# Modulated two-stream network with feed-forward, windowed attention and long-convolution layers

A Trainium2 kernel in raw Bass, and a series of changes to it. Each change is traced through the code, then its result is given.

The SP queue streams weight units into a three-slot `raw` buffer; ScalarE and VectorE split each unit into `whi` and `wlo`, six slots each, and TensorE forms each `product` from three matmuls into PSUM. Beside the feed-forward turns VectorE works through modulation jobs: each job takes eight steps, a multiply and then multiply-adds, over the blocks of `wm`, and TensorE sums the result over partitions. The Pool queue refills `wm` load by load (loads 1 and 3 go to `wm_alt`), and the first four loads are consumed directly by TensorE in `ahead`. All order between engines comes from counting semaphores, among them `wm_landed` and `alt_landed` for arrivals, `wm_used` and `gemv` for reads that are done, and `hi_done`, `lo_done` and `pe_done` for the weight ring.

## The inputs

The reference program's inputs, by name, type and shape:

~~~text
x: float32 [1, 256, 1024]
c: float32 [1, 1024]
ctx: float32 [1, 256, 1024]
c_ctx: float32 [1024]
w_mod: float32 [2, 1024, 9216]
b_mod: float32 [2, 9216]
norm_g: float32 [2, 6, 1024]
ffn_w_gate: float32 [2, 2, 1024, 2816]
ffn_w_up: float32 [2, 2, 1024, 2816]
ffn_w_down: float32 [2, 2, 2816, 1024]
ab_w_in: float32 [1, 1024, 3072]
na_rpb: float32 [1, 8, 15, 31]
sc_conv_w: float32 [1, 3, 512]
ab_w_out: float32 [1, 1024, 1024]
hy_w_in: float32 [1, 1024, 3072]
hy_short_w: float32 [1, 3, 3072]
hy_f_w1: float32 [1, 33, 64]
hy_f_b1: float32 [1, 64]
hy_f_w2: float32 [1, 64, 64]
hy_f_b2: float32 [1, 64]
hy_f_w3: float32 [1, 64, 64]
hy_f_b3: float32 [1, 64]
hy_f_w4: float32 [1, 64, 2048]
hy_sin_freq: float32 [1, 64]
hy_bias: float32 [1, 1024]
hy_w_out: float32 [1, 1024, 1024]
~~~

## The kernel

This version passes the check below. Parts that the changes do not touch are left out, as marked.

~~~python
import math
from contextlib import ExitStack
import numpy as np
import concourse.bass as bass
from concourse import mybir
F32 = mybir.dt.float32
F32R = mybir.dt.float32r
ACT = mybir.ActivationFunctionType
ALU = mybir.AluOpType
AX = mybir.AxisListType
P = 128
D = 1024
T = 256
KT = D // P
DFF = 2816
FT = DFF // P
FH = FT // 2
HEADS = 8
DH = 64
GRID_W = 64
ROWS = T // GRID_W
KH, KW = 8, 16
EPS = 1e-6
HY_EMB = 33
HY_FFN = 64
NEG = -1e30
RING = 6
RAW = 3
UNIT = 1024
PER_FFN = 3 * FT
U_CD = PER_FFN
U_AB = U_CD + FT
U_ABO = U_AB + 24
U_F2 = U_ABO + 8
U_HY = U_F2 + 2 * PER_FFN
U_HYO = U_HY + 24
U_F4 = U_HYO + 8
UNITS = U_F4 + PER_FFN
FFN_OF = [(0, 0), (0, 1), (1, 0), (1, 1)]
U_FFN = [0, U_F2, U_F2 + PER_FFN, U_F4]
PAIR0 = [0, 2 * FT, 3 * FT, 4 * FT]
ACT0 = [0, 2 * FT, 3 * FT, 4 * FT]
LOOPS = [{1: 6, 6: 10}, {1: 10}, {1: 5, 6: 8}, {1: 10}]
LAT, CTX = 0, 1
DUAL = 5
PASSES = [(0, b, h, s) for b in range(DUAL) for h in range(2) for s in (LAT, CTX)] \
    + [(l, b, h, LAT) for l, b0 in ((0, DUAL), (1, 0)) for b in range(b0, 9) for h in range(2)]
LOADS = [(l, b, h) for l in range(2) for b in range(9) for h in range(2)]
AHEAD = 4
T_AHEAD = 2 * AHEAD
DUAL_TURNS = 2 * DUAL - AHEAD
WIDE = 2 * FH
JOB_T = [T_AHEAD, T_AHEAD + WIDE, T_AHEAD + WIDE + FH, len(PASSES)]
JOB_L = [AHEAD, JOB_T[1] - 2 * DUAL, JOB_T[2] - 2 * DUAL, len(LOADS)]
JOB_TURNS = [FH, FH, JOB_T[3] - JOB_T[2], 0]
POST, PRE = "post", "pre"
NORMS = [(PRE, 0, LAT, 0, 0, 1), (PRE, 0, CTX, 0, 0, 1),
# ... lines 58 to 64 left out
NTH = [sum(n[0] == NORMS[q][0] for n in NORMS[:q]) for q in range(len(NORMS))]
NORM_UNIT = {2: PER_FFN, 4: U_AB, 6: U_F2, 8: U_FFN[2], 10: U_HY, 12: U_F4, 14: UNITS}
S_NORM = 0
S_CONV = S_NORM + 96
S_SHORT = S_CONV + 12
S_BIAS = S_SHORT + 72
S_COLS = S_BIAS + 8
def first_pass(layer, block, stream):
    return PASSES.index((layer, block, 0, stream))
def pass_step(layer, block):
    return 2 if layer == 0 and block < DUAL else 1
def turns_of(f):
    i = 0
    while i < FH:
        end = LOOPS[f].get(i)
        yield i, end
        i = end or i + 1
def mod_column(layer, block, stream, m):
    return 4 * PASSES.index((layer, block, m // 4, stream)) + m % 4
def mod_count(layer, block, stream):
    t = PASSES.index((layer, block, 1, stream))
    return t // 2 + 1 if t < T_AHEAD else AHEAD + sum(t >= t0 for t0 in JOB_T[:3])
def program(nc, wstream, wmod, cjob, cvec_in, bmod, small, x_in, ctx_in, rpb, mask_in, ident_in, turn_in, zfeat, fw1, fw2,
            fw3, fw4, fcols, window_in, dft_in, out):
    with ExitStack() as ctx:
        def sb(name, shape, dt=F32):
            return ctx.enter_context(nc.sbuf_tensor(name, shape, dt))
        def ps(name, shape):
            return ctx.enter_context(nc.psum_tensor(name, shape, F32))
        def sem(name):
            return ctx.enter_context(nc.semaphore(name))
# ... lines 96 to 140 left out
        act_ctx = take(FT, T)
        wm_alt = act_ctx[:, 0:16, :].rearrange("p a b -> p (a b)").rearrange("p (k n) -> p k n", n=512)
        at[0] = KT * T
        bias = take(4, 2, T)
# ... lines 145 to 179 left out
        def region(i):
            return gu[:, i % 2, 0:T]
        def acc_tile(m):
            return acc[:, m // 2, (m % 2) * T:(m % 2) * T + T]
        def scaled(q):
            return sq if q == 1 else z
        def spectrum_bank(i):
            return [gu[:, 0, :], gu[:, 1, :], job_p[:, :]][i % 3]
        def scores(i):
            return [gu[:, 0, :], gu[:, 1, :], job_p[:, :], mean_p[:, :]][i % 4]
        landed = [sem(f"unit_landed{i}") for i in range(RAW)]
        hi_done, lo_done, pe_done = sem("hi_done"), sem("lo_done"), sem("pe_done")
        wm_landed = [sem("wm_landed0"), sem("wm_landed1")]
        gemv, colsum, mod_ready = sem("gemv_step"), sem("colsum_done"), sem("mod_ready")
        const_in, x_landed, ctx_landed, bias_in = sem("const_in"), sem("x_landed"), sem("ctx_landed"), [sem(f"bias_in{i}") for i in range(4)]
        filt_in, dft_landed = sem("filt_in"), sem("dft_landed")
        made = sem("constants_made")
        c_landed = sem("c_landed")
        alt_landed = [sem("wm_alt_landed0"), sem("wm_alt_landed1")]
        wm_used, row_out, cols_done = sem("wm_used"), sem("row_out"), sem("cols_done")
        lat_pair, y_copied = sem("latent_pair_done"), sem("y_copied")
        cs_ready = sem("cs_ready")
# ... lines 202 to 205 left out
        proj_out, conv_step = sem("proj_out"), sem("conv_step")
        s_done, s_max, p_exp, p_norm = sem("s_done"), sem("s_max"), sem("p_exp"), sem("p_norm")
        soft_step = sem("soft_step")
        pt_done, pt_out, pv_done = sem("pt_done"), sem("pt_out"), sem("pv_done")
        masked = sem("masked")
        m_half, m_ready = sem("m_hi_done"), sem("m_ready")
        hy_act, hy_step, u_ready = sem("hy_act"), sem("hy_step"), sem("u_ready")
        fp, fa, fd = sem("filter_pe"), sem("filter_act"), sem("filter_dve")
        tr_done, un_out, uf_done, yf_step = sem("tr_done"), sem("un_out"), sem("uf_done"), sem("yf_step")
        inv_done, inv_step = sem("inv_done"), sem("inv_step")
        stored = sem("stored")
        X = [x_lat, x_ctx]
        block = ctx.enter_context(nc.Block())
        @block.sync
        def _(sp):
            def load(u, phase):
                sp.dma_start(raw[:, phase % RAW, :],
                             wstream[u] if isinstance(u, int) else
                             wstream[bass.ds(u, 1)].rearrange("a p n -> p (a n)")).then_inc(landed[phase % RAW], 16)
            sp.dma_start(cvec[:, :, :], cvec_in).then_inc(c_landed, 16)
            sp.dma_start(x_lat[:, :, :], x_in).then_inc(x_landed, 16)
            sp.dma_start(cs[:, :], cjob).then_inc(const_in, 16)
            sp.dma_start(sm[:, :], small).then_inc(const_in, 16)
            sp.dma_start(bm[:, :], bmod).then_inc(const_in, 16)
            sp.dma_start(ident[:, :], ident_in).then_inc(const_in, 16)
            sp.dma_start(turn[:, :], turn_in).then_inc(const_in, 16)
            sp.dma_start(mask[:, :], mask_in).then_inc(const_in, 16)
            sp.wait_ge(wm_landed[0], 16)
            sp.dma_start(x_ctx, ctx_in).then_inc(ctx_landed, 16)
            sp.wait_ge(wm_landed[0], 32)
            for u in range(RAW):
                load(u, u)
            for u in range(RAW, RING):
                sp.wait_ge(lo_done, u - RAW + 1)
                load(u, u)
            turns = UNITS // RING
            with sp.Fori(1, turns) as i:
                for k in range(RING):
                    sp.wait_ge(lo_done, i * RING + (k - RAW + 1))
                    load(i * RING + k, k)
            for u in range(turns * RING, UNITS):
                sp.wait_ge(lo_done, u - RAW + 1)
                load(u, u)
            sp.wait_ge(x_upd, 4 * 7)
            sp.dma_start(out, x_lat[:, :, :]).then_inc(stored, 16)
            sp.wait_ge(stored, 16)
        @block.gpsimd
        def _(pool):
            def load_job(l, used=None, count=None, dst=wm, sems=wm_landed):
                for half in range(2):
                    if used is not None:
                        pool.wait_ge(used, count(half))
                    src = wmod[l] if isinstance(l, int) else wmod[bass.ds(l, 1)].rearrange("a p k n -> p (a k) n")
                    pool.dma_start(dst[:, 4 * half:4 * half + 4, :],
                                   src[:, 4 * half:4 * half + 4, :]).then_inc(sems[half], 16)
            def steps_before(l):
                return lambda half: l * 8 + (12 + 4 * half)
            def load_bias(h):
                if h >= 4:
                    pool.wait_ge(p_exp, 2 * (h - 4) + 2)
                for r in range(ROWS):
                    src = bass.AP(rpb.tensor, rpb.offset + (h * 15 + 7 - r) * 127,
                                  [[1, GRID_W], [127, ROWS], [1, GRID_W]])
                    q0 = (r % 2) * GRID_W
                    dst = bias[q0:q0 + GRID_W, h % 4, r // 2, :].rearrange("p (y k) -> p y k", y=ROWS)
                    pool.dma_start(dst, src).then_inc(bias_in[h % 4], 16)
            def mask_bias(h):
                pool.wait_ge(bias_in[h % 4], 64 * (h // 4 + 1))
                v = bias[:, h % 4, :, :].rearrange("p t (y k) -> p (t y) k", y=ROWS)
                nc.gpsimd.tensor_tensor(v, v, mask[:, :].unsqueeze(1).to_broadcast([P, 2 * ROWS, GRID_W]),
                                        ALU.add).then_inc(masked, 1)
            load_job(0)
            load_job(1, dst=wm_alt, sems=alt_landed)
            load_job(2, wm_used, lambda half: 1 + half)
            load_job(3, wm_used, lambda half: 3 + half, wm_alt, alt_landed)
            load_job(AHEAD, wm_used, lambda half: 5 + half)
            with pool.Fori(1, DUAL_TURNS) as i:
                load_job(i + AHEAD, gemv, lambda half: i * 16 + (4 * half - 4))
            with pool.Fori(AHEAD + DUAL_TURNS, JOB_L[1] + 1) as l:
                load_job(l, gemv, steps_before(l))
            pool.wait_ge(const_in, 16 * 6)
            pool.wait_ge(pe_done, U_AB)
            for h in range(4):
                load_bias(h)
            for h in range(4):
                mask_bias(h)
            for h in range(4, HEADS):
                load_bias(h)
                mask_bias(h)
            pool.wait_ge(x_upd, 4 * 3)
            pool.dma_start(zf[0:HY_EMB, :], zfeat).then_inc(filt_in, 16)
            pool.dma_start(fw[0:HY_EMB, 0:64], fw1).then_inc(filt_in, 16)
            pool.dma_start(fw[0:HY_FFN, 64:128], fw2).then_inc(filt_in, 16)
            pool.dma_start(fw[0:HY_FFN, 128:192], fw3).then_inc(filt_in, 16)
            pool.dma_start(fc[0:HY_FFN, :], fcols).then_inc(filt_in, 16)
            pool.dma_start(dft, dft_in).then_inc(dft_landed, 16)
            pool.dma_start(w4[0:HY_FFN, :], fw4).then_inc(filt_in, 16)
            pool.dma_start(window, window_in).then_inc(filt_in, 16)
            with pool.Fori(JOB_L[1] + 1, len(LOADS)) as l:
                load_job(l, gemv, steps_before(l))
        @block.scalar
        def _(a):
            def split_hi(u, phase, first=False):
                turn = u * 16 if isinstance(u, int) else None
                if isinstance(u, int):
# ... lines 311 to 316 left out
                nc.scalar.activation(whi[:, phase % RING, :], raw[:, phase % RAW, :], ACT.Copy).then_inc(hi_done, 1)
            def split(u):
                if u.base < UNITS or u.i is not None:
                    if u.i is None and u.base >= UNITS:
                        return
                    split_hi(u if u.i is not None else u.base, u.base)
            def squares(q):
# ... lines 324 to 332 left out
                for c in range(4):
                    if kind == PRE and q > 1:
                        a.wait_ge(x_upd, 4 * NTH[q - 1] + c + 1)
                    src = acc[:, c, :] if kind == POST else X[stream][:, 2 * c:2 * c + 2, :]
                    dst = sq[:, 2 * c:2 * c + 2, :]
                    if kind == POST:
                        dst = dst.rearrange("p a b -> p (a b)")
                    nc.scalar.activation(dst, src, ACT.Square).then_inc(sq_done, 1)
            def roots(q):
                a.wait_ge(sum_done, q + 1)
                if q:
                    a.wait_ge(rstd_done, q)
                nc.scalar.activation(root[:, :], mean_p[:, 0:T], ACT.Sqrt, bias=eps[:, 0:1]).then_inc(root_done, 1)
            def h_his(q, chunks=range(4)):
                p = NTH[q]
                stream = NORMS[q][2]
                for c in chunks:
                    a.wait_ge(hf_done, 8 * p + 2 * c + 2)
                    nc.scalar.activation(h_hi[stream][:, 2 * c:2 * c + 2, :], scaled(q)[:, 2 * c:2 * c + 2, :],
                                         ACT.Copy).then_inc(hh_done, 1)
            def gate_silu(n, s):
                nc.scalar.activation(gated[:, s, :], gu[:, s, 0:T], ACT.Silu).then_inc(silu_done, 1)
            def act_his(n, s):
                a.wait_ge(act_mul, n + 1)
                nc.scalar.activation(act_hi[:, s, :], act[:, s, :], ACT.Copy).then_inc(act_hi_done, 1)
            def ffn_turn(u, n, both=False, ft=None, between={}):
                for k in range(6):
                    s = (k // 2) % 2
                    if k in (1, 3):
                        if both:
                            a.wait_ge(lat_pair, ft + (s + 1))
                            gate_silu(n + 2 * s, 0)
                            act_his(n + 2 * s, s)
                            a.wait_ge(pe_done, at_unit(u, k + 1))
                            gate_silu(n + (2 * s + 1), 1)
                        else:
                            a.wait_ge(pe_done, at_unit(u, k + 1))
                            gate_silu(n + s, s)
                            act_his(n + s, s)
                    split(u.plus(k + RING))
                    if k in between:
                        between[k]()
            def ffn(f, peeled={}):
                for i, end in turns_of(f):
                    if end is None:
                        ffn_turn(Unit(U_FFN[f] + 6 * i), PAIR0[f] + 2 * i, between=peeled.get(i, {}))
                    else:
                        with a.Fori(i, end) as j:
                            ffn_turn(Unit(U_FFN[f], j), j * 2 + PAIR0[f])
            def row(l):
                a.wait_ge(wm_used, 2 * l + 2)
                if l:
                    a.wait_ge(cols_done, l)
                nc.scalar.activation(row_sb[0:2, :], [job_p, gu[:, 0, :]][l % 2][0:2, :], ACT.Copy).then_inc(row_out, 1)
            def batch_rows(b):
                a.wait_ge(colsum, JOB_T[b + 1] - T_AHEAD)
                a.wait_ge(cols_done, AHEAD + b)
                nc.scalar.activation(row_sb[:, :], job_p[0:WIDE, :], ACT.Copy).then_inc(row_out, 1)
            a.wait_ge(c_landed, 16)
# ... lines 392 to 415 left out
            def context_his(ft, s, u):
                a.wait_ge(pe_done, at_unit(u, -1))
                src = act_ctx[:, ft, :] if isinstance(ft, int) else act_ctx[:, bass.ds(ft, 1), :].rearrange("p a b -> p (a b)")
                nc.scalar.activation(act_hi[:, s, :], src, ACT.Copy).then_inc(act_hi_done, 1)
            a.wait_ge(act_mul, 2 * FT)
            context_his(0, 0, Unit(U_CD))
# ... lines 422 to 425 left out
            for ft in range(RING):
                split(Unit(U_CD + ft + RING))
                context_his(ft + 2, ft % 2, Unit(U_CD + ft + 2))
                if ft == 2:
# ... lines 430 to 471 left out
            def exps(h):
                for t in range(2):
                    i = 2 * h + t
                    a.wait_ge(s_max, i + 1)
                    if h >= 2:
                        a.wait_ge(pt_done, i - 3)
                    nc.scalar.activation(prob[:, i % 4, :], scores(i), ACT.Exp, bias=stats[:, i % 4, 1:2],
                                         accum_out=stats[:, i % 4, 2:3]).then_inc(p_exp, 1)
# ... lines 480 to 506 left out
            def sine(l):
                a.wait_ge(fd, FD_SIN[l])
                nc.scalar.activation(hid[0:HY_FFN, :], sin_r[0:HY_FFN, :], ACT.Sin).then_inc(fa, 1)
# ... lines 510 to 532 left out
            for idx in range(24):
# ... lines 534 to 537 left out
                nc.scalar.activation(conv[:, idx % 4, :], region(idx), ACT.Copy,
                                     scale=sm[:, S_SHORT + 24 + j:S_SHORT + 25 + j]).then_inc(hy_act, 1)
                split(Unit(U_HY + idx + RING))
                if idx in (TR_AT[0] + 1, TR_AT[1] + 1):
                    g = (TR_AT[0] + 1, TR_AT[1] + 1).index(idx)
# ... lines 543 to 548 left out
            for c in range(8):
                a.wait_ge(pe_done, U_HYO + c + 1)
                split(Unit(U_HYO + c + RING))
            squares(12)
            roots(12)
# ... lines 554 to 560 left out
        def _(v):
            def split(u):
                if u.i is None and u.base >= UNITS:
                    return
                v.wait_ge(hi_done, at_unit(u, 1))
                nc.vector.tensor_tensor(wlo[:, u.base % RING, :], raw[:, u.base % RAW, :],
                                        whi[:, u.base % RING, :].bitcast(F32), ALU.subtract).then_inc(lo_done, 1)
            def job_ops(t, row_, landed_, kts):
                for kt in kts:
                    if kt in (0, 4) and landed_ is not None:
                        v.wait_ge(wm_landed[kt // 4], landed_)
                    fixed = isinstance(t, int)
                    if not (fixed and t == T_AHEAD and kt == 0):
                        v.wait_ge(gemv, t * 8 + (kt - 8 * T_AHEAD))
                    c = cs[:, t * 8 + kt:t * 8 + kt + 1] if fixed else cs[:, bass.ds(t * 8 + kt, 1)]
                    if kt == 7:
                        if not (fixed and t == T_AHEAD):
                            v.wait_ge(colsum, t - T_AHEAD)
                        nc.vector.tensor_copy(hot[:, :], one_in[:, row_:row_ + WIDE] if isinstance(row_, int)
                                              else one_in[:, bass.ds(row_, WIDE)])
                    dst = total if kt == 7 else part
                    if kt == 0:
                        ins = nc.vector.tensor_scalar(dst[:, :], wm[:, kt, :], c, None, ALU.mult)
                    else:
                        ins = nc.vector.scalar_tensor_tensor(out=dst[:, :], in0=wm[:, kt, :], scalar=c,
                                                             in1=part[:, :], op0=ALU.mult, op1=ALU.add)
                    ins.then_inc(gemv, 1)
            def ahead_out(l):
                v.wait_ge(cols_done, l + 1)
                v.wait_ge(const_in, 16 * 6)
                nc.vector.tensor_tensor(mod[:, 8 * l:8 * l + 8].rearrange("p (s i) -> p s i", s=2),
                                        gu[:, 1, 0:8].rearrange("p (i s) -> p s i", s=2),
                                        bm[:, 8 * l:8 * l + 8].rearrange("p (s i) -> p s i", s=2),
                                        ALU.add).then_inc(mod_ready, 1)
            def batch_out(b):
                t, n = JOB_T[b], JOB_T[b + 1] - JOB_T[b]
                v.wait_ge(cols_done, AHEAD + b + 1)
                nc.vector.tensor_tensor(mod[:, 4 * t:4 * (t + n)].rearrange("p (t i) -> p t i", i=4),
                                        job_p[:, 0:4 * n].rearrange("p (i t) -> p t i", i=4),
                                        bm[:, 4 * t:4 * (t + n)].rearrange("p (t i) -> p t i", i=4),
                                        ALU.add).then_inc(mod_ready, 1)
# ... lines 602 to 612 left out
            def norm_scale(q):
# ... lines 614 to 621 left out
                for c in range(4):
                    dst = scaled(q)[:, 2 * c:2 * c + 2, :]
                    src = X[stream][:, 2 * c:2 * c + 2, :]
                    if q == 2:
                        src = dst
                        v.wait_ge(y_copied, c + 1)
                    elif kind == POST:
                        src = acc[:, c, :].rearrange("p (a b) -> p a b", a=2)
                    nc.vector.tensor_tensor(dst, src, rstd[:, :].unsqueeze(1).to_broadcast([P, 2, T]),
                                            ALU.mult).then_inc(z_done, 1)
            def post(q):
# ... lines 633 to 643 left out
            def pre(q):
                v.wait_ge(x_upd, 4 * NTH[q - 1] + 4)
                norm_coef(q)
                norm_scale(q)
                pre_rest(q)
            def pre_rest(q):
# ... lines 650 to 653 left out
                def affine(c):
                    v.wait_ge(z_done, 4 * q + c + 1)
                    for m in (2 * c, 2 * c + 1):
                        col = mod_column(layer, shift, stream, m)
                        nc.vector.tensor_scalar(z[:, m, :], z[:, m, :], coef[:, q, m:m + 1], mod[:, col:col + 1],
                                                ALU.mult, ALU.add).then_inc(hf_done, 1)
                def rest(c):
                    v.wait_ge(hf_done, 8 * p + 2 * c + 2)
                    v.wait_ge(hh_done, 4 * p + c + 1)
                    nc.vector.tensor_tensor(h_lo[stream][:, 2 * c:2 * c + 2, :], z[:, 2 * c:2 * c + 2, :],
                                            h_hi[stream][:, 2 * c:2 * c + 2, :].bitcast(F32), ALU.subtract).then_inc(h_ready, 1)
                affine(0)
                affine(1)
                rest(0)
                affine(2)
                rest(1)
                affine(3)
                rest(2)
                rest(3)
            def gate_up(n, s, dst):
                v.wait_ge(silu_done, n + 1)
                nc.vector.tensor_tensor(dst, gated[:, s, :], gu[:, s, T:2 * T], ALU.mult).then_inc(act_mul, 1)
            def act_los(n, na, s):
                v.wait_ge(act_hi_done, na + 1)
                v.wait_ge(act_mul, n + 1)
                nc.vector.tensor_tensor(act_lo[:, s, :], act[:, s, :], act_hi[:, s, :].bitcast(F32),
                                        ALU.subtract).then_inc(act_lo_done, 1)
            def ffn_turn(u, n, na, job, between={}):
                def ops(*kts):
                    if job is not None:
                        job_ops(*job, kts)
                for k in range(6):
                    s = (k // 2) % 2
                    if k in (0, 2):
                        ops(2 * k, 2 * k + 1)
                    if k in (1, 3):
                        gate_up(n + s, s, act[:, s, :])
                        ops(2 * k)
                        act_los(n + s, na + s, s)
                        ops(2 * k + 1)
                    if k == 3:
                        split(u.plus(2 + RING))
                    if k != 2:
                        split(u.plus(k + RING))
                    if k in between:
                        between[k]()
            def ffn(f, peeled={}):
                n0, a0, t0, l0, jobs = PAIR0[f], ACT0[f], JOB_T[f], JOB_L[f], JOB_TURNS[f]
                def job(i):
                    return (i + t0, i, i * 16 + 16 * (l0 - 1))
                for i, end in turns_of(f):
                    if end is None:
                        ffn_turn(Unit(U_FFN[f] + 6 * i), n0 + 2 * i, a0 + 2 * i, job(i) if i < jobs else None,
                                 peeled.get(i, {}))
                    else:
                        with v.Fori(i, end) as j:
                            ffn_turn(Unit(U_FFN[f], j), j * 2 + n0, j * 2 + a0, job(j) if i < jobs else None)
            def both_turn(u, n, ft, i, dual):
                t, r = i * 2 + T_AHEAD, i * 2
                if dual:
                    at_a, at_b = i * 16 + 16 * (AHEAD - 1), None
                else:
                    at_a = i * 32 + 16 * (AHEAD + DUAL_TURNS - 2 * DUAL_TURNS - 1)
                    at_b = at_a + 16
                plan = {0: (0, 1, 2, 3), 1: (4, 5, 6, 7), 2: (8, 9, 10, 11), 3: (12, 13, 14), 4: (15,)}
                def op(x):
                    if x < 8:
                        job_ops(t, r, at_a, (x,))
                    else:
                        job_ops(t + 1, r + 1, at_b, (x - 8,))
                for k in range(6):
                    s = (k // 2) % 2
                    ops = plan.get(k, ())
                    if k in (1, 3):
                        gate_up(n + 2 * s, 0, act[:, s, :])
                        for x in ops[:2]:
                            op(x)
                        act_los(n + 2 * s, ft + s, s)
                        for x in ops[2:]:
                            op(x)
                        dst = act_ctx[:, ft + s, :] if isinstance(ft, int) \
                            else act_ctx[:, bass.ds(ft + s, 1), :].rearrange("p a b -> p (a b)")
                        gate_up(n + (2 * s + 1), 1, dst)
                    else:
                        for x in ops:
                            op(x)
                    split(u.plus(k + RING))
            nc.vector.memset(mean_mat[:, :], 1.0 / D).then_inc(made, 1)
            nc.vector.memset(one_in[:, :], 0.0).then_inc(made, 1)
            nc.vector.memset(eps[:, :], EPS).then_inc(made, 1)
            v.wait_ge(made, 2)
# ... lines 745 to 748 left out
            norm_scale(1)
            for l in range(AHEAD):
                ahead_out(l)
            norm_coef(0)
            norm_coef(1)
            split(Unit(0))
            pre_rest(0)
            split(Unit(1))
            pre_rest(1)
            for u in range(2, RING):
                split(Unit(u))
            v.wait_ge(made, 4)
            v.wait_ge(cs_ready, 2)
            for i, end in turns_of(0):
                if end is None:
                    both_turn(Unit(6 * i), 4 * i, 2 * i, i, i < DUAL_TURNS)
                else:
                    with v.Fori(i, end) as j:
                        both_turn(Unit(0, j), j * 4, j * 2, j, i < DUAL_TURNS)
            def context_los(ft, s):
                v.wait_ge(act_hi_done, ft + (FT + 1))
                src = act_ctx[:, ft, :] if isinstance(ft, int) else act_ctx[:, bass.ds(ft, 1), :].rearrange("p a b -> p (a b)")
                nc.vector.tensor_tensor(act_lo[:, s, :], src, act_hi[:, s, :].bitcast(F32),
                                        ALU.subtract).then_inc(act_lo_done, 1)
            v.wait_ge(act_mul, 2 * FT)
# ... lines 774 to 780 left out
            for ft in range(RING):
                split(Unit(U_CD + ft + RING))
                context_los(ft + 2, ft % 2)
                if ft == 0:
# ... lines 785 to 787 left out
            with v.Fori(1, FT // RING) as i:
                for k in range(RING):
                    split(Unit(U_CD + k + RING, i))
                    context_los(i * RING + (k + 2), k % 2)
            for ft in range(FT // RING * RING, FT):
                split(Unit(U_CD + ft + RING))
                if ft + 2 < FT:
                    context_los(ft + 2, ft % 2)
# ... lines 796 to 810 left out
            for idx in range(24):
                split(Unit(U_AB + idx + RING))
                if idx == 0:
                    post(4)
# ... lines 815 to 831 left out
            def soft_of(i):
                return soft_base[i]
# ... lines 834 to 845 left out
            def pair_out(pair):
                v.wait_ge(pv_done, 2 * pair + 2)
                o = acc[:, 2 + pair % 2, 0:T]
                nc.vector.tensor_copy(m_hi[:, pair, :], o).then_inc(m_half, 1)
                v.wait_ge(m_half, 4 + pair + 1)
                nc.vector.tensor_tensor(m_lo[:, pair, :], o, m_hi[:, pair, :].bitcast(F32),
                                        ALU.subtract).then_inc(m_ready, 1)
# ... lines 853 to 866 left out
            for c in range(8):
                split(Unit(U_ABO + c + RING))
            post(6)
            pre(7)
# ... lines 871 to 875 left out
            def step(ins):
                ins.then_inc(fd, 1)
                count[0] += 1
            def settle():
                v.wait_ge(fd, count[0])
            TWO_PI = 2 * math.pi
            c1 = 6.28125
# ... lines 883 to 885 left out
            H = slice(0, HY_FFN)
# ... lines 887 to 902 left out
            def filter_sums(i):
# ... lines 904 to 914 left out
                step(nc.vector.scalar_tensor_tensor(out=m_f[:, th, cols], in0=m_f[:, th, cols], scalar=-2.0,
                                                    in1=p_f[:, th, cols], op0=ALU.mult, op1=ALU.add))
                assert count[0] == FD_SUM[i]
            ffn(2, peeled=at_steps([BATCH_AT] + FILTER_AT, [lambda: batch_out(2)]
                                   + [lambda l=l: sine_argument(l) for l in range(3)]
                                   + [lambda i=i: filter_sums(i) for i in range(4)]))
            post(10)
            pre(11)
# ... lines 923 to 957 left out
            def prod_tmp(i):
                return wm[:, 2 * i:2 * i + 2, :]
            for idx in range(24):
                taps(idx)
                split(Unit(U_HY + idx + RING))
                if idx == 0:
                    v.wait_ge(fd, count[0])
                if idx in (13, 21):
                    spectrum_product((13, 21).index(idx))
# ... lines 967 to 978 left out
            for c in range(8):
                split(Unit(U_HYO + c + RING))
            post(12)
            pre(13)
# ... lines 983 to 985 left out
        def _(pe):
            def product(out_, w_hi, w_lo, x_hi, x_lo, start, stop):
                nc.tensor.matmul(out_, w_hi, x_hi, start=start, stop=False, skip_group_check=True)
                nc.tensor.matmul(out_, w_hi, x_lo, start=False, stop=False, skip_group_check=True)
                return nc.tensor.matmul(out_, w_lo, x_hi, start=False, stop=stop, skip_group_check=True)
            def wblock(u, kt):
                s = u.base % RING
                return whi[:, s, kt * P:(kt + 1) * P], wlo[:, s, kt * P:(kt + 1) * P]
# ... lines 994 to 1002 left out
            def job_sum(t, first=False):
                pe.wait_ge(gemv, t * 8 + (8 - 8 * T_AHEAD))
                nc.tensor.matmul(job_p[0:WIDE, :], hot[:, :], total[:, :], start=first, stop=True,
                                 skip_group_check=True).then_inc(colsum, 1)
            def batch_columns(b):
                n = JOB_T[b + 1] - JOB_T[b]
                pe.wait_ge(row_out, AHEAD + b + 1)
                for i in range(4):
                    ins = nc.tensor.matmul(job_p[:, i * n:(i + 1) * n], row_sb[:, i * P:(i + 1) * P],
                                           turn[0:WIDE, GRID_W - WIDE:GRID_W - WIDE + n], start=True, stop=True)
                ins.then_inc(cols_done, 1)
# ... lines 1014 to 1021 left out
            def down(uk, s, first, stop):
                pe.wait_ge(lo_done, at_unit(uk, 1))
                for m in range(KT):
                    ins = product(acc_tile(m), *wblock(uk, m), act_hi[:, s, :], act_lo[:, s, :],
                                  first and m % 2 == 0, stop)
                ins.then_inc(pe_done, 1)
            def ffn_turn(u, n, na, t, xs, first=False, acc_free=0, wait_h=None, stop=False, between={}):
                for k in range(6):
                    s = (k // 2) % 2
                    uk = u.plus(k)
                    if k < 4:
                        if k % 2 == 0:
                            pe.wait_ge(act_mul, n + (s - 1))
                        column_unit(uk, gu[:, s, (k % 2) * T:(k % 2) * T + T], xs,
                                    wait_h if k == 0 else None)
                    else:
                        s = k - 4
                        if first and s == 0:
                            pe.wait_ge(z_done, acc_free)
                        pe.wait_ge(act_lo_done, na + (s + 1))
                        down(uk, s, first and s == 0, stop and s == 1)
                    if k == 5 and t is not None:
                        job_sum(t, first)
                    if k in between:
                        between[k]()
            def ffn(f, p, acc_free, peeled={}):
                xs = (h_hi[LAT], h_lo[LAT])
                n0, a0, t0, u0, jobs = PAIR0[f], ACT0[f], JOB_T[f], U_FFN[f], JOB_TURNS[f]
                for i, end in turns_of(f):
                    if end is None:
                        ffn_turn(Unit(u0 + 6 * i), n0 + 2 * i, a0 + 2 * i, t0 + i if i < jobs else None, xs, i == 0,
                                 acc_free, 4 * p if i == 0 else None, i == FH - 1, peeled.get(i, {}))
                    else:
                        with pe.Fori(i, end) as j:
                            ffn_turn(Unit(u0, j), j * 2 + n0, j * 2 + a0, j + t0 if i < jobs else None, xs)
            def ahead(l):
                src, sems = ((wm, wm_landed), (wm_alt, alt_landed))[l % 2]
                if l >= 2:
                    pe.wait_ge(row_out, l - 1)
                for kt in range(KT):
                    if kt % 4 == 0:
                        pe.wait_ge(sems[kt // 4], 16 * (l // 2 + 1))
                    ins = nc.tensor.matmul([job_p, gu[:, 0, :]][l % 2][0:2, :], cvec[:, kt, :], src[:, kt, :],
                                           start=(kt == 0), stop=(kt == KT - 1))
                    if kt == 3:
                        ins.then_inc(wm_used, 1)
                ins.then_inc(wm_used, 1)
            def ahead_columns(l):
                pe.wait_ge(row_out, l + 1)
                if l == 0:
                    pe.wait_ge(const_in, 16 * 6)
                else:
                    pe.wait_ge(mod_ready, l)
                for i in range(4):
                    ins = nc.tensor.matmul(gu[:, 1, 2 * i:2 * i + 2], row_sb[0:2, i * P:(i + 1) * P], ident[0:2, 0:2],
                                           start=True, stop=True)
                ins.then_inc(cols_done, 1)
            pe.wait_ge(cs_ready, 1)
            ahead(0)
            pe.wait_ge(made, 4)
            mean_of(0)
            ahead(1)
            ahead_columns(0)
            mean_of(1)
            ahead(2)
            ahead_columns(1)
            ahead(3)
            ahead_columns(2)
            ahead_columns(3)
            def both_turn(u, n, ft, i, first=False, stop=False):
                t = i * 2 + T_AHEAD
                for k in range(6):
                    s = (k // 2) % 2
                    uk = u.plus(k)
                    if k < 4:
                        pe.wait_ge(lo_done, at_unit(uk, 1))
                        for stream in (LAT, CTX):
                            if k % 2 == 0 and not (first and k == 0):
                                pe.wait_ge(act_mul, n + (2 * s + stream - 1))
                            for kt in range(KT):
                                if first and k == 0 and kt % 2 == 0:
                                    pe.wait_ge(h_ready, 4 * stream + kt // 2 + 1)
                                ins = product(gu[:, stream, (k % 2) * T:(k % 2) * T + T], *wblock(uk, kt),
                                              h_hi[stream][:, kt, :], h_lo[stream][:, kt, :], kt == 0, kt == KT - 1)
                            if stream == CTX:
                                ins.then_inc(pe_done, 1)
                            elif k % 2:
                                ins.then_inc(lat_pair, 1)
                    else:
                        s = k - 4
                        pe.wait_ge(act_lo_done, ft + (s + 1))
                        down(uk, s, first and s == 0, stop and s == 1)
                    if k == 2:
                        job_sum(t, first)
                    if k == 5:
                        job_sum(t + 1)
            pe.wait_ge(mod_ready, AHEAD)
            for i, end in turns_of(0):
                if end is None:
# ... lines 1121 to 1124 left out
            def context_down(u, ft, s, first=False, stop=False):
                pe.wait_ge(act_lo_done, ft + (FT + 1))
                down(u, s, first, stop)
# ... lines 1128 to 1157 left out
            for c in range(4):
                u = Unit(U_AB + 20 + c)
                s = u.base % RING
                pe.wait_ge(lo_done, u.base + 1)
                for half in range(2):
                    kt = 2 * c + half
                    w_hi, w_lo = (w[:, s, half * 512:half * 512 + 512] for w in (whi, wlo))
                    for t in range(4):
                        st = t // 2
# ... lines 1167 to 1184 left out
            pe.wait_ge(proj_out, 24)
            pe.wait_ge(mod_ready, AHEAD + 1)
            score(0)
            score(1)
# ... lines 1189 to 1223 left out
            E = slice(0, HY_EMB)
            H = slice(0, HY_FFN)
# ... lines 1226 to 1233 left out
            def filter_out(i):
                th, half = i % 2, i // 2
                if i == 0:
                    pe.wait_ge(fa, 3)
                    pe.wait_ge(mod_ready, AHEAD + 3)
                else:
                    pe.wait_ge(fd, FD_SUM[i - 1])
# ... lines 1241 to 1310 left out
class Unit:
    def __init__(self, base, i=None):
        self.base, self.i = base, i
    def plus(self, k):
        return Unit(self.base + k, self.i)
def at_unit(u, k):
    if isinstance(u, int):
        return u + k
    return u.base + k if u.i is None else u.i * 6 + (u.base + k)
PI_F = float(np.float32(3.1415925))
FD_SIN = [7, 14, 21]
FD_SUM = [21 + 5, 21 + 9, 21 + 14, 21 + 18]
FP_DFT = 7
SPECTRUM = [(half, what, w) for half in range(2) for what in ("re", "sine") for w in range(2)] \
    + [(half, "nyquist", 0) for half in range(2)]
BATCH_AT = (5, 0)
FILTER_AT = [(8, 5), (9, 1), (9, 3), (9, 5), (10, 1), (10, 2), (10, 4)]
def at_steps(places, calls):
    table = {}
    for (turn_, k), call in zip(places, calls):
        table.setdefault(turn_, {})[k] = call
    return table
TR_AT = (9, 17)
def hy_tile(idx):
    if idx < 16:
        return 8 + idx // 2 if idx % 2 == 0 else 16 + idx // 2
    return idx - 16
def HY_STEPS(idx):
    return 2 * (idx + 1) + (min(idx + 1, 16) // 2) + max(idx + 1 - 16, 0)
def columns(w):
    k, n = w.shape
    return w.reshape(k // P, P, n // P, P).transpose(2, 1, 0, 3).reshape(n // P, P, k)
def rows(w):
    return w.reshape(w.shape[0] // P, P, D)
def pack_ffn(g, u, d):
    g, u, d = columns(g), columns(u), rows(d)
    return np.stack([g[0::2], u[0::2], g[1::2], u[1::2], d[0::2], d[1::2]], 1).reshape(-1, P, UNIT)
# ... lines 1348 to 1370 left out
    def stream(s):
        return s[0].T.reshape(KT, P, T).transpose(1, 0, 2)
# ... lines 1373 to 1375 left out
def constants():
# ... lines 1377 to 1380 left out
    mask = np.tile(np.where(inside, 0.0, NEG).astype(f)[::-1], (2, 1))
# ... lines 1382 to 1400 left out
_ORDER = ["wstream", "wmod", "cjob", "cvec_in", "bmod", "small", "x_in", "ctx_in", "rpb", "mask_in", "ident_in", "turn_in", "zfeat",
          "fw1", "fw2", "fw3", "fw4", "fcols", "window_in", "dft_in"]
def kernel(**inputs):
# ... lines 1404 to 1410 left out
    for name in _ORDER:
        a = _np.ascontiguousarray(packed[name])
        arrays[f"in_{name}_dram"] = a
        args.append(nc.dram_tensor(f"in_{name}_dram", a.shape, _mybir.dt.from_np(a.dtype), kind="ExternalInput").ap())
    args.append(nc.dram_tensor("out_0_dram", (P, KT, T), _mybir.dt.float32, kind="ExternalOutput").ap())
# ... lines 1416 to 1420 left out
~~~

## The check

Each version is built for the chip and then run in the instruction-level simulator with its race detector on. The run must end, and the outputs must be finite and agree with the reference within bounds. A version can fail by a data race (a PSUM bank conflict among them), a semaphore race, a deadlock, NaN or inf, wrong values, a read of memory that it has not written, or a refusal by the build. The simulator fills memory that was never written with NaN and refuses most reads of bytes that still belong to an earlier tile.

## Change 1, to the kernel above

~~~diff
--- before.py
+++ after.py
@@ -230,9 +230,9 @@
             sp.dma_start(ident[:, :], ident_in).then_inc(const_in, 16)
             sp.dma_start(turn[:, :], turn_in).then_inc(const_in, 16)
             sp.dma_start(mask[:, :], mask_in).then_inc(const_in, 16)
-            sp.wait_ge(wm_landed[0], 16)
+            sp.wait_ge(wm_landed[0], 32)
             sp.dma_start(x_ctx, ctx_in).then_inc(ctx_landed, 16)
-            sp.wait_ge(wm_landed[0], 32)
+            sp.wait_ge(wm_landed[0], 64)
             for u in range(RAW):
                 load(u, u)
             for u in range(RAW, RING):
@@ -252,14 +252,14 @@
         @block.gpsimd
         def _(pool):
             def load_job(l, used=None, count=None, dst=wm, sems=wm_landed):
-                for half in range(2):
+                for part_ in range(4):
                     if used is not None:
-                        pool.wait_ge(used, count(half))
+                        pool.wait_ge(used, count(part_))
                     src = wmod[l] if isinstance(l, int) else wmod[bass.ds(l, 1)].rearrange("a p k n -> p (a k) n")
-                    pool.dma_start(dst[:, 4 * half:4 * half + 4, :],
-                                   src[:, 4 * half:4 * half + 4, :]).then_inc(sems[half], 16)
+                    pool.dma_start(dst[:, 2 * part_:2 * part_ + 2, :],
+                                   src[:, 2 * part_:2 * part_ + 2, :]).then_inc(sems[part_ // 2], 16)
             def steps_before(l):
-                return lambda half: l * 8 + (12 + 4 * half)
+                return lambda part_: l * 8 + (10 + 2 * part_)
             def load_bias(h):
                 if h >= 4:
                     pool.wait_ge(p_exp, 2 * (h - 4) + 2)
@@ -276,11 +276,11 @@
                                         ALU.add).then_inc(masked, 1)
             load_job(0)
             load_job(1, dst=wm_alt, sems=alt_landed)
-            load_job(2, wm_used, lambda half: 1 + half)
-            load_job(3, wm_used, lambda half: 3 + half, wm_alt, alt_landed)
-            load_job(AHEAD, wm_used, lambda half: 5 + half)
+            load_job(2, wm_used, lambda part_: 1 + part_ // 2)
+            load_job(3, wm_used, lambda part_: 3 + part_ // 2, wm_alt, alt_landed)
+            load_job(AHEAD, wm_used, lambda part_: 5 + part_ // 2)
             with pool.Fori(1, DUAL_TURNS) as i:
-                load_job(i + AHEAD, gemv, lambda half: i * 16 + (4 * half - 4))
+                load_job(i + AHEAD, gemv, lambda part_: i * 16 + (2 * part_ - 6))
             with pool.Fori(AHEAD + DUAL_TURNS, JOB_L[1] + 1) as l:
                 load_job(l, gemv, steps_before(l))
             pool.wait_ge(const_in, 16 * 6)
@@ -700,7 +700,7 @@
             def ffn(f, peeled={}):
                 n0, a0, t0, l0, jobs = PAIR0[f], ACT0[f], JOB_T[f], JOB_L[f], JOB_TURNS[f]
                 def job(i):
-                    return (i + t0, i, i * 16 + 16 * (l0 - 1))
+                    return (i + t0, i, i * 32 + 32 * (l0 - 1))
                 for i, end in turns_of(f):
                     if end is None:
                         ffn_turn(Unit(U_FFN[f] + 6 * i), n0 + 2 * i, a0 + 2 * i, job(i) if i < jobs else None,
@@ -711,10 +711,10 @@
             def both_turn(u, n, ft, i, dual):
                 t, r = i * 2 + T_AHEAD, i * 2
                 if dual:
-                    at_a, at_b = i * 16 + 16 * (AHEAD - 1), None
+                    at_a, at_b = i * 32 + 32 * (AHEAD - 1), None
                 else:
-                    at_a = i * 32 + 16 * (AHEAD + DUAL_TURNS - 2 * DUAL_TURNS - 1)
-                    at_b = at_a + 16
+                    at_a = i * 64 + 32 * (AHEAD + DUAL_TURNS - 2 * DUAL_TURNS - 1)
+                    at_b = at_a + 32
                 plan = {0: (0, 1, 2, 3), 1: (4, 5, 6, 7), 2: (8, 9, 10, 11), 3: (12, 13, 14), 4: (15,)}
                 def op(x):
                     if x < 8:
@@ -1060,7 +1060,7 @@
                     pe.wait_ge(row_out, l - 1)
                 for kt in range(KT):
                     if kt % 4 == 0:
-                        pe.wait_ge(sems[kt // 4], 16 * (l // 2 + 1))
+                        pe.wait_ge(sems[kt // 4], 32 * (l // 2 + 1))
                     ins = nc.tensor.matmul([job_p, gu[:, 0, :]][l % 2][0:2, :], cvec[:, kt, :], src[:, kt, :],
                                            start=(kt == 0), stop=(kt == KT - 1))
                     if kt == 3:
~~~

The change splits each job load in `load_job` into four transfers of two `kt` blocks, two per semaphore, and rewrites the refill counts and the landing thresholds to match. Two things are to be checked: whether every wait on `wm_landed` and `alt_landed` passes only when both transfers of its half have landed, and whether each transfer's wait on `wm_used` or `gemv` covers the last read of the blocks it overwrites.

`load_job` sends `part_` 0 and 1 to `sems[0]` and 2 and 3 to `sems[1]`, 16 each, so a load adds 32 per semaphore. `wm` takes loads 0, 2, 4, 5 and on. SP waits for 32 and 64, and `ahead` for `32 * (l // 2 + 1)`. Turn 0 of `both_turn` asks for 96, three loads; turn 6 asks for 288 for load 10, the ninth; `ffn(1)` starts at 608 for load 20, the nineteenth. A following load cannot fill the count early: load 2 waits for `wm_used` behind `ahead(0)`, load 5 for `gemv` 10. Every threshold is whole loads.

`ahead(0)` raises `wm_used` to 1 after `kt` 3 and to 2 after `kt` 7; load 2 waits for 1, 1, 2, 2, load 3 for 3, 3, 4, 4 and load 4 for 5, 5, 6, 6. The second job of dual turn i-1, the last to read load i+3, ends at step 16i, and the waits 16i-6, 16i-4, 16i-2 and 16i are its `kt` 1, 3, 5 and 7. `steps_before(l)` gives 8l+10 to 8l+16, the same four steps of the preceding load's last job.

Verdict: it passes the check.

Result: the version passed the check.

## Change 2, on top of change 1

~~~diff
--- before.py
+++ after.py
@@ -684,17 +684,15 @@
                         job_ops(*job, kts)
                 for k in range(6):
                     s = (k // 2) % 2
-                    if k in (0, 2):
-                        ops(2 * k, 2 * k + 1)
+                    if k == 0:
+                        ops(0, 1)
                     if k in (1, 3):
+                        kt = {1: 2, 3: 5}[k]
                         gate_up(n + s, s, act[:, s, :])
-                        ops(2 * k)
+                        ops(kt)
                         act_los(n + s, na + s, s)
-                        ops(2 * k + 1)
-                    if k == 3:
-                        split(u.plus(2 + RING))
-                    if k != 2:
-                        split(u.plus(k + RING))
+                        ops(kt + 1, kt + 2)
+                    split(u.plus(k + RING))
                     if k in between:
                         between[k]()
             def ffn(f, peeled={}):
~~~

In the vector engine's `ffn_turn` the change places the eight job steps at different points of the turn and issues the `split` of the third unit at `k == 2` instead of `k == 3`. Two things are to be checked: whether `split` at `k == 2` waits on a `hi_done` count reachable without later vector work, and whether `ops` issues `kt` 0 to 7 once each in ascending order.

In the turn at unit u, `split(u.plus(k + RING))` at `k == 2` waits for `hi_done` at u+9. ScalarE issues that unit's split at its own `k == 2`. Apart from the `between` calls, its printed waits earlier in the turn are `pe_done` at u+2 and, in `act_his`, `act_mul` at n+1, which `gate_up` at `k == 1` has already issued. SP loads unit u+8 after `lo_done` u+6, whose split was issued before this turn. TensorE's unit u+2, which shares the ring slot, waits for `act_mul` at n, made by earlier `gate_up` calls. ScalarE's wait for n+2 stands at `k == 3`, after its split. The count therefore needs no later vector work.

`ops(0, 1)` runs at `k == 0`. At `k == 1`, `kt` is 2: `ops(2)`, then `ops(3, 4)`. At `k == 3`, `kt` is 5: `ops(5)`, then `ops(6, 7)`. That is 0 to 7 once each, ascending, so every step finds the `gemv` count its predecessor left. Step 4 now waits on `wm_landed[1]` at `k == 1`, but for those transfers `steps_before` asks only for `gemv` steps of the preceding job, and Pool's other waits ahead of load 21, the last of them `x_upd` at 12, belong to the layers before `ffn(1)`.

Verdict: it passes the check.

Result: the version passed the check.

## Change 3, to the kernel above

~~~diff
--- before.py
+++ after.py
@@ -276,11 +276,11 @@
                                         ALU.add).then_inc(masked, 1)
             load_job(0)
             load_job(1, dst=wm_alt, sems=alt_landed)
-            load_job(2, wm_used, lambda half: 1 + half)
-            load_job(3, wm_used, lambda half: 3 + half, wm_alt, alt_landed)
-            load_job(AHEAD, wm_used, lambda half: 5 + half)
+            load_job(2, wm_used, lambda part_: 1 + part_ // 2)
+            load_job(3, wm_used, lambda part_: 3 + part_ // 2, wm_alt, alt_landed)
+            load_job(AHEAD, wm_used, lambda part_: 5 + part_ // 2)
             with pool.Fori(1, DUAL_TURNS) as i:
-                load_job(i + AHEAD, gemv, lambda half: i * 16 + (4 * half - 4))
+                load_job(i + AHEAD, gemv, lambda part_: i * 16 + (2 * part_ - 6))
             with pool.Fori(AHEAD + DUAL_TURNS, JOB_L[1] + 1) as l:
                 load_job(l, gemv, steps_before(l))
             pool.wait_ge(const_in, 16 * 6)
~~~

The change rewrites the count functions passed to `load_job` for loads 2, 3 and `AHEAD` and for the `DUAL_TURNS` loop in terms of `part_`, leaving the body of `load_job` as it is. Two things are to be checked: whether each `wm_used` count covers the `ahead` matmuls that read the half being overwritten, and whether each `gemv` count in the loop covers the `job_ops` reads of its half of `wm`.

`load_job` still loops `for half in range(2)` and calls `count(half)`, so `part_` is 0 or 1. For load 2, `1 + part_ // 2` gives 1 both times. `ahead(0)` raises `wm_used` to 1 on the matmul of `kt` 3 and to 2 on that of `kt` 7. The transfer of half 1 writes `wm[:, 4:8, :]`, whose blocks the matmuls of `kt` 4 to 7 read.

With a count of 1 the Pool may issue that transfer as soon as `kt` 3 is done, while TensorE has yet to read block 4 of load 0. No other wait stands between the two, so load 2 can overwrite data still in use. Loads 3 and 4 have the same gap, with 3, 3 and 5, 5.

In the `DUAL_TURNS` loop half 0 waits for 16i-6, though block 3 is last read at step 16i-4, and half 1 waits for 16i-4, though blocks 4 to 7 are read at steps 16i-3 to 16i. That is a second fault; load 2 comes first in the Pool's program.

Verdict: it fails with a data race.

Result: the version failed with a data race.

~~~text
RaceCondition: Single-core race (core 0)
WRITE(wm) without proper synchronization with prior op READ(wm) which is PE instruction #5, but this WRITE is only synchronized with PE instructions through #4. The current op is SDMA packets on SWDGE queue 0 (qPoolDynamic) engines 0,1,2,3,4,5,6,7,8,9,10,11,12,13,14,15 (#5 on engine 0).
Prior Instruction I-4427 :  PE Matmult wait:S[wm_landed1]>=16 out=[dt.float32@job_p_set:[[512, 2], [1, 512]]] in=[dt.float32@wm_set+2048:[[4096, 128], [1, 512]], dt.float32@cvec_set+8:[[16, 128], [1, 2]]] start_tensor_calc=False stop_tensor_calc=False tile_size=(128, 32) tile_position=(0, 0) 
[cut]
~~~

## Change 4, on top of change 2

~~~diff
--- before.py
+++ after.py
@@ -1058,7 +1058,7 @@
                     pe.wait_ge(row_out, l - 1)
                 for kt in range(KT):
                     if kt % 4 == 0:
-                        pe.wait_ge(sems[kt // 4], 32 * (l // 2 + 1))
+                        pe.wait_ge(sems[kt // 4], 16 * (l // 2 + 1))
                     ins = nc.tensor.matmul([job_p, gu[:, 0, :]][l % 2][0:2, :], cvec[:, kt, :], src[:, kt, :],
                                            start=(kt == 0), stop=(kt == KT - 1))
                     if kt == 3:
~~~

The change sets the threshold at which `ahead` waits on `wm_landed` and `alt_landed` to 16 per load of a buffer in place of 32. Two things are to be checked: whether that threshold is reached only when all four `kt` blocks of the half have landed in `wm` or `wm_alt`, and whether the `wm_used` increments in `ahead` release a half to `load_job` only after its last matmul has read it.

`load_job(0)` issues its four transfers with no wait between them, and `part_` 0 and 1 each add 16 to `wm_landed[0]`. At `kt` 0, `ahead(0)` waits for 16 * (0 // 2 + 1) = 16 and then reads blocks 0 to 3 of `wm`. The half is complete only at 32. The Trainium skill, "DMA: Bandwidth & Descriptors", says that for a transfer issued from the Pool queue all 16 engines post their own increment and that two transfers in flight on one semaphore can fill each other's count. A value of 16 may therefore come from either transfer or from a mixture. For l = 2 the threshold is 32, which load 0 alone supplies.

`wm_used` rises on the matmuls of `kt` 3 and `kt` 7. The skill's "TensorE: Matmul & The Clock Gate" says that matmuls complete in program order, so counts 2l+1 and 2l+2 do mark a half as read.

The release holds, but the first wait of `ahead(0)` identifies neither transfer. On a chip its matmuls can read blocks that have not arrived.

Verdict: it fails with a semaphore race.

Result: the version failed with a semaphore race.

~~~text
SemaphoreRace: PE (I-4484) waits for semaphore $106 wm_landed0 >= 16, which can be met by Pool (I-140) (incremented it to 16) and also by Pool (I-141) (incremented it to 32): on hardware the wait may pass after either.
~~~
